# A change to a kernel

A Trainium2 kernel in raw Bass. Each change is traced through the code before it is run; then its result is given, and at the end why.

## The inputs

From the reference program:

~~~python
D_MODEL = 1024
BATCH = 1
SEQ = 256
DEPTH = 1
CHUNK = 64
EPS = 1e-6
A_HEADS = 16
A_HEAD_DIM = 64
A_WIDTH = A_HEADS * A_HEAD_DIM
LEFT_CHUNKS = 8
BAND = (LEFT_CHUNKS + 1) * CHUNK
REL_CLIP = 128
SSM_INNER = 2 * D_MODEL
SSM_HEAD_DIM = 64
SSM_HEADS = SSM_INNER // SSM_HEAD_DIM
SSM_GROUPS = 4
SSM_HPG = SSM_HEADS // SSM_GROUPS
SSM_STATE = 128
CONV_WIDTH = 4
CONV_CH = SSM_INNER + 2 * SSM_GROUPS * SSM_STATE
DT_MIN = 0.001
DT_MAX = 0.1
MEM_LEN = 256
X_HEADS = 4
X_HEAD_DIM = 256
X_WIDTH = X_HEADS * X_HEAD_DIM
N_BRANCH = 3
IN_SPLITS = (
    A_WIDTH,
    2 * A_WIDTH,
    3 * A_WIDTH,
    3 * A_WIDTH + SSM_INNER,
    3 * A_WIDTH + SSM_INNER + CONV_CH,
    3 * A_WIDTH + SSM_INNER + CONV_CH + SSM_HEADS,
    3 * A_WIDTH + SSM_INNER + CONV_CH + SSM_HEADS + X_WIDTH,
)
IN_COLS = 3 * A_WIDTH + SSM_INNER + CONV_CH + SSM_HEADS + X_WIDTH + N_BRANCH * D_MODEL
N_EXPERTS = 32
TOP_K = 4
D_EXPERT = D_MODEL
SWIGLU_LIMIT = 7.0
SWIGLU_ALPHA = 1.702
~~~

The reference program's inputs, by name, type and shape:

~~~text
x: float32 [1, 256, 1024]
mem: float32 [1, 256, 1024]
norm_mix: float32 [1, 1024]
w_in: float32 [1, 1024, 12320]
a_q_gain: float32 [1, 64]
a_k_gain: float32 [1, 64]
a_rel_bias: float32 [1, 16, 257]
conv_w: float32 [1, 4, 3072]
conv_b: float32 [1, 3072]
dt_bias: float32 [1, 32]
a_log: float32 [1, 32]
d_skip: float32 [1, 32]
ssm_norm: float32 [1, 2048]
norm_mem: float32 [1, 1024]
w_mem_kv: float32 [1, 1024, 2048]
x_q_gain: float32 [1, 256]
x_k_gain: float32 [1, 256]
w_br_a: float32 [1, 1024, 1024]
w_br_b: float32 [1, 2048, 1024]
w_br_c: float32 [1, 1024, 1024]
w_out: float32 [1, 1024, 1024]
norm_ffn: float32 [1, 1024]
w_router: float32 [1, 1024, 32]
b_router: float32 [1, 32]
w_gate: float32 [1, 32, 1024, 1024]
b_gate: float32 [1, 32, 1024]
w_up: float32 [1, 32, 1024, 1024]
b_up: float32 [1, 32, 1024]
w_down: float32 [1, 32, 1024, 1024]
b_down: float32 [1, 32, 1024]
~~~

## The kernel

This version passes the check below. Parts that the changes do not touch are left out, as marked.

~~~python
from contextlib import ExitStack
import concourse.bass as bass
from concourse import mybir
P = 128
F32 = mybir.dt.float32
F32R = mybir.dt.float32r
BF16 = mybir.dt.bfloat16
I32 = mybir.dt.int32
U32 = mybir.dt.uint32
ALU = mybir.AluOpType
ACT = mybir.ActivationFunctionType
AX = mybir.AxisListType.X
EPS = 1e-6
D = 1024
T = 256
TT = T // P
KC = D // P
NB = 512
# ... lines 19 to 29 left out
EXPERTS, TOP_K = 32, 4
BLK = 64
PASSES = T // BLK
# ... lines 33 to 47 left out
QUARTERS = 4
UNITS = QUARTERS * len(BLOCKS)
# ... lines 50 to 61 left out
GEMM = block_groups()
GEMM_AT = {g: n for n, g in enumerate(GEMM)}
HEADS = [("a", h) for h in range(A_HEADS)] + [("x", h) for h in range(X_HEADS)]
def first(name, i=0):
    return QUARTERS * BLOCK_AT[(name, i)]
def block_end(name, i):
    return first(name, 2 * i + 1 if name == "bb" else i) + QUARTERS
def schedule():
    extra = [[] for _ in range(UNITS + 2)]
    def at(w, *step):
        extra[w].append(step)
    for n, (name, i) in enumerate(BLOCKS):
        if name == "bb":
# ... lines 75 to 81 stand in the diff
        w = first("xbc", i)
        at(w + 5, "conv", 2 * i)
# ... lines 84 to 91 left out
    for part in range(5):
# ... lines 93 to 124 left out
    for c2 in range(4):
# ... lines 126 to 133 left out
    at(first("bc", 1), "mergedT", 0)
    at(first("wo", 0) + 1, "mergedT", 1)
# ... lines 136 to 145 stand in the diff
        s.append(("gemm", name, i, w % QUARTERS, w))
        if w + SPLITS - 1 < UNITS:
# ... lines 148 to 153 left out
def misc_index():
    at, n = {}, 0
    for step in SCHED:
        at[step] = n
# ... lines 158 to 164 stand in the diff
def values_end(m):
    return MISC_AT[("values", m) + HEADS[m]] + 1
def ssm_end(u):
    return MISC_AT[("ssm", u, u // TT, u % TT)] + 1 + u % TT
def hybrid_block_kernel(nc, x, mem, g_mix, w_in, w_dt, a_gains, rel_rev, conv_w, conv_b, dt_bias, a_log, d_skip,
                        g_ssm, g_mem, w_mem_kv, x_gains, w_br_a, w_br_b, w_br_c, w_out, norm_ffn, w_router,
                        b_router, w_gate, b_gate, w_up, b_up, w_down, b_down, bias_dram, out):
    with ExitStack() as ctx:
        def sb(name, shape, dt=F32):
            return ctx.enter_context(nc.sbuf_tensor(name, shape, dt))
        sems = {}
        def sem(name):
            if name not in sems:
                sems[name] = ctx.enter_context(nc.semaphore(name))
            return sems[name]
        REGION = 2048
        N_REGIONS = 14
# ... lines 182 to 189 left out
        S = placed("regions", [P, N_REGIONS + 7, REGION], F32, 0)
# ... lines 191 to 193 left out
        def by_token(i):
            return S[:, i].rearrange("p (t d) -> p t d", t=TT)
        def by_channel(i):
            return S[:, i].rearrange("p (c t) -> p c t", c=KC)
        def split_pair(hi, lo):
            return [SR[:, r].rearrange("p (c t) -> p c t", c=KC) for r in (hi, lo)]
        x_sb, xn = by_token(0), by_token(7)
# ... lines 201 to 219 left out
        qx_raw, kx_raw, vx = by_token(12), by_token(13), by_token(2)
        kxT, qxT = by_channel(3), by_channel(6)
# ... lines 222 to 229 stand in the diff
        bias_parts = placed("bias_parts", [P, 3, D], BF16, WEIGHTS_END)
        sig = sb("sig", [P, TT, NB])
        ident = sb("ident", [P, P])
        upto = sb("upto", [P, P])
        after = sb("after", [P, P])
# ... lines 235 to 244 stand in the diff
        cb_sb = sb("cb_sb", [P, CONV_T])
        head_rows = sb("head_rows", [P, 4, SSM_HEADS])
        wdt_sb = S[:, 9, 0:KC * SSM_HEADS].rearrange("p (c h) -> p c h", c=KC)
        wr_sb = sb("wr_sb", [P, KC, EXPERTS])
        craw = sb("craw", [P, 2, 2, T + TAPS])
        work = sb("work", [P, 4, NB])
        tmp = sb("tmp", [P, 2, NB])
        cbm = sb("cbm", [P, 2, 384])
        stat = sb("stat", [P, 256])
# ... lines 254 to 257 left out
        sums = stat[:, 196:200].rearrange("p (b t) -> p b t", b=2)
        ss_m, rs_m = stat[:, 200:202], stat[:, 202:204]
        ss_y = stat[:, 49:57]
# ... lines 261 to 267 stand in the diff
        idxf = stat[:, 88:104].rearrange("p (t k) -> p t k", t=TT)
        e4 = stat[:, 104:112].rearrange("p (t k) -> p t k", t=TT)
        s4 = stat[:, 112:114]
        root_in, root_out = stat[:, 128:160], stat[:, 160:192]
        idx8 = sb("idx8", [P, TT, 8], U32)
        npass_i = sb("npass_i", [1, 1], I32)
        upto_r = sb("upto_r", [P, P], F32R)
        ones_r = sb("ones_r", [P, P], F32R)
        chosen_r = sb("chosen_r", [P, TT, EXPERTS], F32R)
# ... lines 277 to 282 left out
        logits = rt[:, 0].rearrange("p (t e) -> p t e", t=TT)
        wts = rt[:, 1].rearrange("p (t e) -> p t e", t=TT)
        part = rt[:, 2].rearrange("p (t e) -> p t e", t=TT)
        chosen = chosen_r[:].bitcast(F32)
        g_sb, u_sb, sg_sb, gu_sb = (work[:, k] for k in range(4))
        act_sb, actT = tmp[:, 0], tmp[:, 1].rearrange("p (c j) -> p c j", c=4)
        yb, xgT = sig[:, 0], sig[:, 1].rearrange("p (c j) -> p c j", c=KC)
        spare = craw[:].rearrange("p a b t -> p (a b t)")
        pick = sb("pick", [P, BLK], BF16)
        hot = spare[:, 64:64 + TT * BLK].rearrange("p (t j) -> p t j", t=TT)
# ... lines 293 to 295 left out
        NPAD = PASSES * EXPERTS + 1
        place4 = tables[:, 0:TT * NPAD].rearrange("p (t i) -> p t i", t=TT)
        weight4 = tables[:, 260:260 + TT * PASSES * EXPERTS].rearrange("p (t i) -> p t i", t=TT)
        picks = tables[:, 520:520 + PASSES * EXPERTS]
        matches = work[:, 2, 0:TT * TOP_K * EXPERTS].rearrange("p (t k e) -> p t k e", t=TT, k=TOP_K)
        matched = work[:, 3, 0:TT * TOP_K * EXPERTS].rearrange("p (t k e) -> p t k e", t=TT, k=TOP_K)
        ps = ctx.enter_context(nc.psum_tensor("ps", [P, 8, NB], F32))
# ... lines 303 to 308 stand in the diff
        bias_landed = [sem(f"bias_landed{k}") for k in range(4)]
        hi_ready, lo_ready, lo_ready_pool = sem("rounded"), sem("rest_by_vector"), sem("rest_by_pool")
        unit_used = sem("quarter_used")
# ... lines 312 to 315 left out
        e_used = [sem(f"expert_used{k}") for k in range(SLOTS)]
        def place(r, k):
            return (r * LOADS + k) % SLOTS, (r * LOADS + k) // SLOTS
        MISC_END = MISC_AT["end"]
        GEMM_END = len(GEMM)
        def pool_rests(n):
            return n // QUARTERS
        def quarter(w):
            m = w // 2
            return halves[:, m % HALVES, 2 * (w % 2):2 * (w % 2) + 2], splits[:, w % SPLITS, 0], splits[:, w % SPLITS, 1]
# ... lines 326 to 338 left out
        def interleaved(v):
            return v.rearrange("q (p c) -> q c p", c=4)
# ... lines 341 to 346 left out
        def _(sp):
# ... lines 348 to 368 left out
            for m in range(2 * len(BLOCKS)):
# ... lines 370 to 377 left out
                if m == 2 * BLOCK_AT[("gc", 0)]:
                    sp.wait_ge(unit_used, first("mv", 1) + 4)
                    expert_load(0, 0)
                    sp.wait_ge(misc_ready, values_end(A_HEADS + X_HEADS - 1))
                    expert_load(0, 1)
                if m == 2 * BLOCK_AT[("bc", 1)]:
                    sp.wait_ge(unit_used, first("ba", 1) + 4)
                    expert_load(0, 2)
# ... lines 386 to 392 stand in the diff
                if m == 2 * BLOCK_AT[("wo", 0)]:
# ... lines 394 to 396 left out
            sp.wait_ge(lo_ready, UNITS - pool_rests(UNITS))
            sp.wait_ge(lo_ready_pool, pool_rests(UNITS))
# ... lines 399 to 411 left out
            sp.wait_ge(sem("passes_known"), 1)
# ... lines 413 to 424 left out
        def _(pool):
# ... lines 426 to 436 left out
            small = sem("small_landed")
            pool.dma_start(cw_sb[:], conv_w).then_inc(small, 16)
            pool.dma_start(cb_sb[:], conv_b).then_inc(small, 16)
            pool.dma_start(wdt_sb, w_dt.rearrange("(c p) n -> p c n", p=P)).then_inc(small, 16)
            pool.dma_start(gmem_sb[:], g_mem).then_inc(small, 16)
# ... lines 442 to 451 stand in the diff
                    w = step[1]
                    raw, hi, lo = quarter(w)
                    pool.wait_ge(hi_ready, w + 1)
                    pool.tensor_tensor(lo, raw, hi.bitcast(F32), ALU.subtract).then_inc(lo_ready_pool, 1)
                elif kind == "xdt":
# ... lines 457 to 467 left out
                    if part < 4 and part % 2 == 0:
                        ins = pool.tensor_tensor(heads(xdt[t]), heads(xs[t]), by_head(dt_sb[:, t]), ALU.mult)
                    elif part < 4:
                        pool.wait_ge(sem("xdt_ready"), 5 * half + part)
                        ins = pool.tensor_tensor(heads(xs[t]), heads(xs[t]), by_head(head_rows[:, 2]), ALU.mult)
                    else:
                        pool.wait_ge(exp_taken, 1)
                        pool.wait_ge(sem("xdt_ready"), 5 * half + 1)
                        ins = pool.tensor_tensor(heads(fx), heads(xdt[0]), by_head(decays[:, 0]), ALU.mult)
# ... lines 477 to 492 left out
        def _(act):
            roots = [0]
            def root(width):
                roots[0] += 1
                act.wait_ge(sem("variance"), roots[0])
                act.activation(root_out[:, 0:width], root_in[:, 0:width], ACT.Sqrt).then_inc(sem("root_ready"), 1)
# ... lines 499 to 512 left out
            for step in SCHED:
# ... lines 514 to 549 left out
                elif kind == "take" and step[1] == "wo":
                    i = step[2]
                    cols = slice(i * NB, (i + 1) * NB)
# ... lines 553 to 560 stand in the diff
                    name, i = step[1:]
                    cols = slice(i * NB, (i + 1) * NB)
# ... lines 563 to 660 left out
                elif kind == "ssm":
                    u, g, t = step[1:]
                    act.wait_ge(sem("gated"), u + 1)
                    if u:
# ... lines 665 to 679 stand in the diff
                with act.Fori(0, EXPERTS) as e:
                    i = b * EXPERTS + e
                    act.wait_ge(sem("g_ready"), i + 1)
                    act.activation(sg_sb, g_sb, ACT.Sigmoid, scale=ALPHA).then_inc(sem("sg_ready"), 1)
                    act.wait_ge(sem("hot_wT_ready"), i + 1)
                    act.activation(hot_wT, ps[:, D_BANK, 0:T].rearrange("p (t j) -> p t j", t=TT),
                                   ACT.Copy).then_inc(sem("scatter_ready"), 1)
# ... lines 687 to 695 stand in the diff
            def link(ins):
                chain[0] += 1
                ins.then_inc(sem("vector_chain"), 1)
                dve.wait_ge(sem("vector_chain"), chain[0])
            misc = [0]
            roots = [0]
            def group():
# ... lines 703 to 724 stand in the diff
            rstd(rs_x, ss_x, D)
# ... lines 726 to 731 left out
            for step in SCHED:
                kind = step[0]
                if kind in ("yT", "memT"):
                    pair, gain = (ybT, gssm_sb) if kind == "yT" else (memT, gmem_sb)
                    for k in range(MISC_GROUPS[kind]):
                        b = group()
                        dve.wait_ge(sem(kind + "_rounded"), 2 * (MISC_GROUPS[kind] * step[1] + k) + 2)
                        for j in range(2):
                            c = 2 * (MISC_GROUPS[kind] * step[1] + k) + j
                            ins = dve.scalar_tensor_tensor(out=pair[1][:, c], in0=ps[:, b, j * T:(j + 1) * T],
# ... lines 742 to 745 left out
                                ins.then_inc(sem("vector_chain"), 1)
                                dve.wait_ge(sem("vector_chain"), chain[0])
# ... lines 748 to 823 left out
                        dve.tensor_reduce(mx[:, t:t + 1], sc[:, lo:hi], AX, ALU.max).then_inc(sem("vector_chain"), 1)
                    dve.wait_ge(sem("vector_chain"), chain[0])
# ... lines 826 to 871 left out
                                ins.then_inc(sem("vector_chain"), 1)
                        dve.wait_ge(sem("vector_chain"), chain[0])
# ... lines 874 to 917 left out
                        .then_inc(sem("vector_chain"), 1)
                    dve.tensor_tensor(cbm[:, g % 2, P:2 * P], ps[:, b, 2 * P:3 * P], upto[:], ALU.mult)\
                        .then_inc(sem("vector_chain"), 1)
                    dve.tensor_copy(cbm[:, g % 2, 2 * P:3 * P], ps[:, b, P:2 * P]).then_inc(misc_taken, 1)
                    dve.wait_ge(sem("vector_chain"), chain[0])
# ... lines 923 to 948 left out
                elif kind == "bias":
# ... lines 950 to 953 left out
                    else:
                        dve.wait_ge(sem("bias_split"), 5 * n + turn)
                    if turn % 2 == 0:
                        ins = dve.tensor_copy(cut, raw)
                    else:
                        col = EXPERTS * (turn // 2 + 1) - 1
# ... lines 960 to 965 stand in the diff
                    for t in range(TT):
                        v = xs[t].rearrange("p (g d) -> p g d", d=GW)
                        dve.tensor_tensor(v, v, ss_y[:, t * GROUPS:(t + 1) * GROUPS].unsqueeze(2)
                                          .to_broadcast([P, GROUPS, GW]), ALU.mult).then_inc(sem("y_normed"), 1)
                elif kind == "take" and step[1] == "wo":
                    i = step[2]
# ... lines 972 to 990 stand in the diff
                    for h in range(2):
                        cols = slice(i * NB, (i + 1) * NB)
                        src = tmp[:, br % 2]
                        if (name, i) == ("bc", 1):
                            n = GEMM_AT[(name, i, h)]
                            dve.wait_ge(unit_used, block_end(name, i))
# ... lines 997 to 1008 left out
                        else:
                            link(dve.tensor_tensor(src, src, sig[:, h], ALU.mult))
# ... lines 1011 to 1073 stand in the diff
                with dve.Fori(0, EXPERTS // ROUND) as j_:
                    j = b_ * (EXPERTS // ROUND) + j_
# ... lines 1076 to 1081 stand in the diff
                            dve.tensor_scalar(hot_w[:, t], iota2[:], place4[:, t, bass.ds(i, 1)],
                                              weight4[:, t, bass.ds(i, 1)], ALU.is_equal, ALU.mult)\
                                .then_inc(sem("hot_w_ready"), 1)
                        dve.wait_ge(sem("gather_ready"), i + 1)
# ... lines 1086 to 1094 left out
                        dve.wait_ge(sem("u_ready"), i + 1)
                        dve.wait_ge(sem("gu_ready"), i + 1)
# ... lines 1097 to 1102 stand in the diff
                for h in range(2):
                    dve.wait_ge(sem("sums_ready"), 2 * t + h + 1)
                    cols = slice(h * NB, (h + 1) * NB)
# ... lines 1106 to 1108 left out
        def _(pe):
            misc = [0]
            def group():
                n = misc[0]
                misc[0] += 1
                if n >= 3:
                    pe.wait_ge(misc_taken, n - 2)
                return MISC_BANKS[n % 3]
# ... lines 1117 to 1120 left out
            def turn(dst, src):
                return pe.transpose(dst, src, ident[:])
            def by_columns(src, c2):
                b = group()
                for j in range(2):
                    for t in range(TT):
                        last = turn(ps[:, b, j * T + t * P:j * T + (t + 1) * P],
                                    src(t)[:, (2 * c2 + j) * P:(2 * c2 + j + 1) * P])
                last.then_inc(misc_ready, 1)
            def three_passes(out, lhs, rhs, start, stop):
# ... lines 1131 to 1136 stand in the diff
                kind = step[0]
# ... lines 1138 to 1142 left out
                elif kind == "gemm":
# ... lines 1144 to 1153 left out
                    if needs:
                        pe.wait_ge(misc_taken, MISC_AT[needs] + MISC_GROUPS[needs[0]])
                    if w < QUARTERS:
# ... lines 1157 to 1163 stand in the diff
                            if name == "xbc":
                                for j in range(2):
                                    cols = slice((2 * h + j) * P, (2 * h + j + 1) * P)
# ... lines 1167 to 1169 left out
                            else:
                                kk = k + KC * (i % 2) if name == "bb" else k
# ... lines 1172 to 1178 stand in the diff
                    name = step[1]
# ... lines 1180 to 1269 left out
                elif kind == "ssm":
# ... lines 1271 to 1283 left out
                    last.then_inc(misc_ready, 1)
                elif kind == "yT":
                    pe.wait_ge(sem("y_normed"), TT)
# ... lines 1287 to 1326 stand in the diff
                    for h in range(2):
                        rows = slice(64 * h, 64 * h + 64)
                        last = pe.matmul(ps[:, ACC[2 * t + h], :], hot_wT[rows, t], yb[rows], start=False, stop=False,
# ... lines 1330 to 1342 stand in the diff
                with pe.Fori(0, EXPERTS // ROUND) as j_:
# ... lines 1344 to 1350 stand in the diff
                            pe.wait_ge(e_landed[slot], (j * TURNS + turns + 1) * 16)
                            for c in range(KC // 2):
                                for h in range(2):
                                    last = pe.matmul(ps[64 * h:64 * h + 64, bank, :], xgT[:, k % 2 * 4 + c],
                                                     eslots[slot][:, c, h * NB:(h + 1) * NB],
                                                     start=(k % 2 == 0 and c == 0), stop=(k % 2 == 1 and c == 3),
# ... lines 1357 to 1362 stand in the diff
                                              start=False, stop=False, skip_group_check=True)
# ... lines 1364 to 1372 left out
                        pe.wait_ge(sem("hot_ready"), i * TT + 2 * TT)
# ... lines 1374 to 1394 left out
    src = {k: np.asarray(v) for k, v in inputs.items()}
# ... lines 1396 to 1423 left out
~~~

## The check

Each version is built for the chip and then run in the instruction-level simulator with its race detector on. The run must end, and the outputs must be finite and agree with the reference within bounds. A version can fail by a data race, a semaphore race, a deadlock, NaN or inf, wrong values, a read of memory that it has not written, or a refusal by the build. The simulator fills memory that was never written with NaN and refuses most reads of bytes that still belong to an earlier tile. The race detector takes semaphore waits and drains, with what follows from them, as order. Queue order serves between TensorE's matmuls and transposes, except in the row-tile case below; on another engine it does not order a compute instruction's write after an earlier compute instruction's read, whatever the distance. It also counts as data races, when nothing orders them, two engines on one PSUM bank and 32-partition quadrant, reads included; two matmuls from different row tiles of one tiling mode into one bank and quadrant; and two Pool instructions in which different Q7 cores both read or both write the same 16 partitions, the cores being counted from each operand's start partition. A wait on an engine's compute instruction covers its earlier compute instructions. Most reads of SBUF or PSUM bytes last written under another tensor's name are refused, padding included.

## Change 1, to the kernel above

~~~diff
--- before.py
+++ after.py
@@ -75,7 +75,8 @@
             if i % 2 == 0:
                 continue
             i = i // 2
-        at(4 * n + 4, "take", name, i)
+        if (name, i) != ("wo", 1):
+            at(4 * n + 4, "take", name, i)
         if name in ("bb", "ba", "bc"):
             at(4 * n + (4 if (name, i) == ("bc", 1) else 5), "merge", name, i)
     for i in range(6):
@@ -136,10 +137,8 @@
     for n in range(3):
         for part in range(5):
             at(first("gc", 0) + 2 + 8 * n + part, "bias", n, part)
-    for i in range(2):
-        w = first("wo", i) + QUARTERS + (1 if i == 0 else 0)
-        at(w, "outT", i)
-        at(w + 1, "logits", i)
+    at(first("wo", 1) + 1, "outT")
+    at(first("wo", 1) + 2, "logits")
     s = [("hT",)] + [("split", w) for w in range(SPLITS - 1)]
     for w in range(UNITS):
         name, i = BLOCKS[w // QUARTERS]
@@ -158,7 +157,9 @@
         n += MISC_GROUPS.get(step[0], 0)
         if step[0] == "ssm":
             n += 1 + step[3]
-    at["places"], at["end"] = n, n + 1
+    at["tail"] = n
+    at["places"] = n + TT
+    at["end"] = n + 2 * TT
     return at
 MISC_AT = misc_index()
 N_UNITS = GROUPS * TT
@@ -222,8 +223,8 @@
         ycT = split_pair(7, 12)
         merged = by_token(5)
         mergedT = split_pair(1, 6)
-        h2, h2T = by_token(12), by_channel(5)
-        gain2, bias_raw = S[:, 4, 0:D], S[:, 4, D:2 * D]
+        h2, xT = by_token(12), by_channel(5)
+        bias_raw = S[:, 4, D:2 * D]
         eslots = [S[:, a:a + 2].rearrange("p a (c n) -> p (a c) n", n=D) for a in (10, 2, 8, 13, 15, 17, 19, 6)]
         bias4 = placed("bias4", [P, 4, T], F32, WEIGHTS_END)
         wdt_r = placed("wdt_r", [P, 2, KC, SSM_HEADS], F32R, WEIGHTS_END + 4 * T)
@@ -235,10 +236,13 @@
         ones = S[:, 13, 0:P]
         iota_i = sb("iota_i", [P, BLK], I32)
         iota_j = sb("iota_j", [P, BLK])
+        iota1 = sb("iota1", [P, BLK])
         iota2 = sb("iota2", [P, 2, BLK])
         steps_b = sb("steps_b", [P, PASSES])
         gmem_sb = sb("gmem_sb", [P, KC])
         gssm_sb = sb("gssm_sb", [P, INNER // P])
+        gain2_sb = sb("gain2_sb", [P, KC])
+        gain2_rows = sb("gain2_rows", [P, KC])
         ag_sb = sb("ag_sb", [P, 2])
         xg_sb = sb("xg_sb", [P, 4])
         cw_sb = sb("cw_sb", [P, CONV_T, TAPS])
@@ -261,7 +265,6 @@
         ss_2 = stat[:, 57:59]
         ss_part = stat[:, 204:208]
         rs_2 = stat[:, 59:61]
-        rs_for_act = stat[:, 208:210]
         npass_f, cmax = stat[:, 61:62], stat[:, 62:63]
         over = stat[:, 64:68]
         mx8 = stat[:, 72:88].rearrange("p (t k) -> p t k", t=TT)
@@ -303,6 +306,7 @@
         GEMM_BANKS, EXP_BANK, MISC_BANKS = (0, 1, 2, 3), 7, (4, 5, 6)
         ACC, G_BANK, U_BANK, X_BANK, D_BANK = (0, 1, 2, 3), 4, 5, 6, 7
         gemm_taken = sem("gemm_taken")
+        gain2_landed = sem("gain2_landed")
         misc_ready, misc_taken = sem("misc_ready"), sem("misc_taken")
         exp_ready, exp_taken = sem("exp_ready"), sem("exp_taken")
         landed = [sem(f"half_landed{k}") for k in range(HALVES)]
@@ -386,7 +390,6 @@
                 if m == 2 * BLOCK_AT[("wo", 1)]:
                     sp.wait_ge(unit_used, first("gc", 1) + 4)
                     sp.dma_start(x_sb, x.rearrange("a (t p) d -> p (a t) d", p=P)).then_inc(sem("x_again"), 16)
-                    sp.dma_start(gain2, norm_ffn.partition_broadcast(P)).then_inc(sem("gain2_landed"), 16)
                 if m == 2 * BLOCK_AT[("gc", 1)]:
                     sp.wait_ge(unit_used, first("ba", 1) + 4)
                     bias_load(0)
@@ -442,10 +445,13 @@
             pool.dma_start(gssm_sb[:], g_ssm).then_inc(small, 16)
             pool.dma_start(ag_sb[:], a_gains).then_inc(small, 16)
             pool.dma_start(xg_sb[:], x_gains).then_inc(small, 16)
-            pool.dma_start(wr_sb[:].rearrange("p (h c) n -> p h c n", h=2),
-                           w_router.rearrange("(h p c) n -> p h c n", h=2, p=P)).then_inc(small, 16)
+            pool.dma_start(wr_sb[:], w_router.rearrange("(c p) n -> p c n", p=P)).then_inc(small, 16)
             for j, row in enumerate((dt_bias, a_log, d_skip, b_router)):
                 pool.dma_start(head_rows[:, j], row.partition_broadcast(P)).then_inc(small, 16)
+            pool.dma_start(gain2_sb[:], norm_ffn.rearrange("(c p) -> p c", p=P),
+                           allow_slow_non_contiguous=True).then_inc(gain2_landed, 16)
+            pool.dma_start(gain2_rows[:].rearrange("p (h c) -> p h c", h=2),
+                           norm_ffn.rearrange("(h p c) -> p h c", h=2, p=P)).then_inc(gain2_landed, 16)
             for step in SCHED:
                 kind = step[0]
                 if kind == "split" and step[1] % QUARTERS == QUARTERS - 1:
@@ -553,8 +559,6 @@
                     for h in range(2):
                         act.wait_ge(gemm_taken, GEMM_AT[("wo", i, h)] + 1)
                         act.wait_ge(sem("br_merged"), 12)
-                        if i:
-                            act.wait_ge(sem("out_squares"), h + 1)
                         act.activation(tmp[:, h], x_sb[:, h, cols], ACT.Square, accum_out=ss_part[:, 2 * i + h:2 * i + h + 1])\
                             .then_inc(sem("out_squares"), 1)
                 elif kind == "take" and step[1:] != ("bc", 1):
@@ -665,15 +669,19 @@
                         act.wait_ge(sem("y_squares"), u)
                     act.activation(sq_junk, xs[t][:, g * GW:(g + 1) * GW], ACT.Square,
                                    accum_out=ss_y[:, t * GROUPS + g:t * GROUPS + g + 1]).then_inc(sem("y_squares"), 1)
-            root(TT)
-            act.wait_ge(sem("second_norm"), 1)
-            act.wait_ge(misc_ready, MISC_AT["places"])
             for t in range(TT):
-                act.activation(h2[:, t], h2[:, t], ACT.Copy, scale=rs_for_act[:, t:t + 1]).then_inc(sem("h2_ready"), 1)
+                act.wait_ge(gemm_taken, GEMM_AT[("wo", 1, t)] + 1)
+                act.wait_ge(sem("out_squares"), TT + t)
+                act.activation(tmp[:, t], x_sb[:, t, NB:2 * NB], ACT.Square, accum_out=ss_part[:, TT + t:TT + t + 1])\
+                    .then_inc(sem("out_squares"), 1)
+                root(1)
+                act.wait_ge(sem("second_norm"), t + 1)
+                for h in range(2):
+                    cols = slice(h * NB, (h + 1) * NB)
+                    act.activation(h2[:, t, cols].rearrange("q (c p) -> q c p", c=4), interleaved(x_sb[:, t, cols]),
+                                   ACT.Copy, scale=rs_2[:, t:t + 1]).then_inc(sem("h2_ready"), 1)
             act.wait_ge(sem("top_shifted"), 1)
             act.activation(e4, e4, ACT.Exp).then_inc(sem("top_exp"), 1)
-            act.wait_ge(sem("gather_ready"), 1)
-            act.activation(xgT.rearrange("p c j -> p (c j)"), ps[:, X_BANK, :], ACT.Copy).then_inc(sem("xg_ready"), 1)
             act.wait_ge(sem("passes_known"), 1)
             n_pass = act.value_load(npass_i[0:1, 0:1], min_val=1, max_val=PASSES)
             with act.Fori(0, n_pass) as b:
@@ -687,9 +695,6 @@
                     act.wait_ge(sem("actT_out"), i + 1)
                     act.activation(actT.rearrange("p c j -> p (c j)"), ps[:, G_BANK, :], ACT.Copy)\
                         .then_inc(sem("actT_ready"), 1)
-                    act.wait_ge(sem("gather_ready"), i + 2)
-                    act.activation(xgT.rearrange("p c j -> p (c j)"), ps[:, X_BANK, :], ACT.Copy)\
-                        .then_inc(sem("xg_ready"), 1)
         @block.vector
         def _(dve):
             chain = [0]
@@ -703,22 +708,28 @@
                 misc[0] += 1
                 dve.wait_ge(misc_ready, misc[0])
                 return MISC_BANKS[(misc[0] - 1) % 3]
-            def rstd(dst, src, width):
+            def variance(dst, src, width):
                 roots[0] += 1
+                dve.tensor_scalar(root_in[:, 0:dst.shape[1]], src, 1.0 / width, EPS, ALU.mult, ALU.add)\
+                    .then_inc(sem("variance"), 1)
+            def inverse_root(dst):
                 n = dst.shape[1]
                 v, r = root_in[:, 0:n], root_out[:, 0:n]
-                dve.tensor_scalar(v, src, 1.0 / width, EPS, ALU.mult, ALU.add).then_inc(sem("variance"), 1)
                 dve.wait_ge(sem("root_ready"), roots[0])
                 link(dve.reciprocal(dst, r))
                 link(dve.tensor_tensor(r, dst, v, ALU.mult))
                 link(dve.tensor_tensor(r, r, dst, ALU.mult))
                 link(dve.tensor_scalar(r, r, -0.5, 1.5, ALU.mult, ALU.add))
-                link(dve.tensor_tensor(dst, dst, r, ALU.mult))
+                return dve.tensor_tensor(dst, dst, r, ALU.mult)
+            def rstd(dst, src, width):
+                variance(dst, src, width)
+                link(inverse_root(dst))
             dve.wait_ge(sem("masks"), 3)
             dve.tensor_copy(upto_r[:], upto[:]).then_inc(sem("vector_side"), 1)
             dve.tensor_copy(ones_r[:], ones).then_inc(sem("vector_side"), 1)
             dve.wait_ge(sem("iota"), 1)
             link(dve.tensor_copy(iota_j[:], iota_i[:]))
+            dve.tensor_scalar(iota1[:], iota_j[:], 1.0, None, ALU.add).then_inc(sem("vector_side"), 1)
             dve.tensor_copy(iota2[:], iota_j[:].unsqueeze(1).to_broadcast([P, 2, BLK])).then_inc(sem("vector_side"), 1)
             dve.tensor_scalar(steps_b[:], iota_j[:, 0:PASSES], float(BLK), None, ALU.mult).then_inc(sem("vector_side"), 1)
             dve.wait_ge(sem("row_squares"), 2)
@@ -960,6 +971,12 @@
                         ins = dve.scalar_tensor_tensor(out=raw, in0=cut, scalar=after[0:96, col:col + 1], in1=raw,
                                                        op0=ALU.mult, op1=ALU.subtract)
                     ins.then_inc(sem("bias_split"), 1)
+                    if (n, turn) == (2, 1):
+                        for p in range(PASSES):
+                            for r in range(3):
+                                rows = slice(EXPERTS * r, EXPERTS * (r + 1))
+                                dve.tensor_copy(picks[rows, p * EXPERTS:(p + 1) * EXPERTS], ident[rows, rows])\
+                                    .then_inc(sem("picks_ready"), 1)
                 elif kind == "ynorm":
                     dve.wait_ge(sem("y_squares"), N_UNITS)
                     rstd(ss_y, ss_y, GW)
@@ -972,19 +989,17 @@
                     cols = slice(i * NB, (i + 1) * NB)
                     dve.wait_ge(unit_used, block_end("wo", i))
                     dve.wait_ge(sem("x_again"), 16)
-                    dve.wait_ge(sem("gain2_landed"), 16)
                     for h in range(2):
                         n = GEMM_AT[("wo", i, h)]
                         dve.tensor_tensor(x_sb[:, h, cols], x_sb[:, h, cols], ps[:, GEMM_BANKS[n % 4], :], ALU.add)\
                             .then_inc(gemm_taken, 1)
-                        dve.wait_ge(gemm_taken, n + 1)
-                        dve.tensor_tensor(h2[:, h, cols].rearrange("q (c p) -> q c p", c=4),
-                                          interleaved(x_sb[:, h, cols]), interleaved(gain2[:, cols]), ALU.mult)\
-                            .then_inc(sem("out_scaled"), 1)
+                    dve.wait_ge(gain2_landed, 32)
+                    dve.tensor_tensor(wr_sb[:], wr_sb[:], gain2_sb[:].unsqueeze(2).to_broadcast([P, KC, EXPERTS]),
+                                      ALU.mult).then_inc(sem("router_scaled"), 1)
                 elif kind == "outT":
-                    for c2 in range(2 * step[1], 2 * step[1] + 2):
+                    for c2 in range(2):
                         b = group()
-                        dve.tensor_copy(h2T[:, 2 * c2:2 * c2 + 2], ps[:, b, :].rearrange("p (c t) -> p c t", c=2))\
+                        dve.tensor_copy(xT[:, 2 * c2:2 * c2 + 2], ps[:, b, :].rearrange("p (c t) -> p c t", c=2))\
                             .then_inc(misc_taken, 1)
                 elif kind == "merge":
                     name, i = step[1:]
@@ -1011,63 +1026,93 @@
                             dve.tensor_tensor(merged[:, h, cols], merged[:, h, cols], src, ALU.add)\
                                 .then_inc(sem("br_merged"), 1)
                         br += 1
-            dve.wait_ge(sem("out_squares"), 2 * TT)
-            link(dve.tensor_tensor(ss_2, ss_part[:, 0:2], ss_part[:, 2:4], ALU.add))
-            rstd(rs_2, ss_2, D)
-            dve.tensor_copy(rs_for_act, rs_2).then_inc(sem("second_norm"), 1)
-            dve.wait_ge(exp_ready, 2 + 2 * N_UNITS)
-            for t in range(TT):
+            across = [P, TOP_K, EXPERTS]
+            def add_out(t):
+                n = GEMM_AT[("wo", 1, t)]
+                if t == 0:
+                    dve.wait_ge(sem("wo_first_tile"), 1)
+                else:
+                    dve.wait_ge(unit_used, UNITS)
+                dve.tensor_tensor(x_sb[:, t, NB:2 * NB], x_sb[:, t, NB:2 * NB], ps[:, GEMM_BANKS[n % 4], :], ALU.add)\
+                    .then_inc(gemm_taken, 1)
+            def take_xT(t):
+                b = group()
+                dve.tensor_copy(xT[:, 4:8, t * P:(t + 1) * P], ps[:, b, :].rearrange("p (c t) -> p c t", c=4))\
+                    .then_inc(misc_taken, 1)
+            def norm_begin(t):
+                dve.wait_ge(sem("out_squares"), TT + t + 1)
+                link(dve.tensor_tensor(ss_2[:, t:t + 1], ss_part[:, t:t + 1], ss_part[:, TT + t:TT + t + 1], ALU.add))
+                variance(rs_2[:, t:t + 1], ss_2[:, t:t + 1], D)
+            def choose(t):
+                inverse_root(rs_2[:, t:t + 1]).then_inc(sem("second_norm"), 1)
+                dve.wait_ge(sem("second_norm"), t + 1)
+                dve.wait_ge(sem("logits_ready"), t + 1)
                 dve.scalar_tensor_tensor(out=logits[:, t], in0=ps[:, EXP_BANK, t * EXPERTS:(t + 1) * EXPERTS],
                                          scalar=rs_2[:, t:t + 1], in1=head_rows[:, 3], op0=ALU.mult, op1=ALU.add)\
-                    .then_inc(exp_taken, 1)
-            dve.wait_ge(exp_taken, 1 + 2 * N_UNITS + TT)
-            for t in range(TT):
-                chain[0] += 1
-                dve.max(mx8[:, t], logits[:, t]).then_inc(sem("vector_chain"), 1)
-            dve.wait_ge(sem("vector_chain"), chain[0])
+                    .then_inc(sem("logits_taken"), 1)
+                dve.wait_ge(sem("logits_taken"), t + 1)
+                link(dve.max(mx8[:, t], logits[:, t]))
+                link(dve.max_index(idx8[:, t], mx8[:, t], logits[:, t]))
+                link(dve.tensor_copy(idxf[:, t], idx8[:, t]))
+                link(dve.tensor_tensor(matches[:, t], iota_j[:, 0:EXPERTS].unsqueeze(1).to_broadcast(across),
+                                       idxf[:, t, 0:TOP_K].unsqueeze(2).to_broadcast(across), ALU.is_equal))
+                with nc.allow_low_precision(reason="sums of zeros and ones"):
+                    dve.tensor_reduce(chosen_r[:, t], matches[:, t].rearrange("p k e -> p e k"), AX, ALU.add)\
+                        .then_inc(sem("chosen_ready"), 1)
+            def find_first(t):
+                b = group()
+                dve.wait_ge(sem("chosen_ready"), t + 1)
+                dve.tensor_tensor(part[:, t], ps[:, b, 0:EXPERTS], chosen[:, t], ALU.mult).then_inc(misc_taken, 1)
+                dve.wait_ge(misc_taken, misc[0])
+                dve.tensor_scalar(hot[:, t], iota1[:], part[:, t, 0:1], None, ALU.is_equal)\
+                    .then_inc(sem("hot_ready"), 1)
+            def find(i):
+                for t in range(TT):
+                    dve.tensor_scalar(hot[:, t], iota_j[:], place4[:, t, bass.ds(i, 1)], None, ALU.is_equal)\
+                        .then_inc(sem("hot_ready"), 1)
+            def take_gathered(n):
+                dve.wait_ge(sem("gather_ready"), n)
+                dve.tensor_tensor(xgT, ps[:, X_BANK, :].rearrange("p (c j) -> p c j", c=KC),
+                                  gain2_rows[:].unsqueeze(2).to_broadcast([P, KC, BLK]), ALU.mult)\
+                    .then_inc(sem("xg_ready"), 1)
+            add_out(0)
+            take_xT(0)
+            norm_begin(0)
+            choose(0)
+            add_out(1)
+            take_xT(1)
+            norm_begin(1)
+            find_first(0)
+            choose(1)
             dve.tensor_tensor(e4, mx8[:, :, 0:TOP_K], mx8[:, :, 0:1].to_broadcast([P, TT, TOP_K]), ALU.subtract)\
                 .then_inc(sem("top_shifted"), 1)
-            for t in range(TT):
-                chain[0] += 1
-                dve.max_index(idx8[:, t], mx8[:, t], logits[:, t]).then_inc(sem("vector_chain"), 1)
-            dve.wait_ge(sem("vector_chain"), chain[0])
-            link(dve.tensor_copy(idxf, idx8[:]))
-            across = [P, TT, TOP_K, EXPERTS]
-            link(dve.tensor_tensor(matches, iota_j[:, 0:EXPERTS].unsqueeze(1).unsqueeze(1).to_broadcast(across),
-                                   idxf[:, :, 0:TOP_K].unsqueeze(3).to_broadcast(across), ALU.is_equal))
-            link(dve.tensor_reduce(part, matches.rearrange("p t k e -> p t e k"), AX, ALU.add))
-            dve.tensor_copy(chosen_r[:], part).then_inc(sem("chosen_ready"), 1)
+            find_first(1)
+            dve.wait_ge(sem("counts_ready"), 1)
+            b = MISC_BANKS[(misc[0] - 1) % 3]
+            dve.tensor_reduce(cmax, ps[:, b, 64:64 + EXPERTS], AX, ALU.max).then_inc(sem("counts_taken"), 1)
+            dve.wait_ge(sem("counts_taken"), 1)
+            link(dve.tensor_scalar(over, steps_b[:], cmax, None, ALU.is_lt))
+            link(dve.tensor_reduce(npass_f, over, AX, ALU.add))
+            dve.tensor_copy(npass_i[:], npass_f[0:1, :]).then_inc(sem("passes_known"), 1)
+            take_gathered(1)
+            dve.memset(yb, 0.0).then_inc(sem("yb_ready"), 1)
             dve.wait_ge(sem("top_exp"), 1)
             link(dve.tensor_reduce(s4, e4, AX, ALU.add))
             link(dve.reciprocal(s4, s4))
             link(dve.tensor_tensor(e4, e4, s4.unsqueeze(2).to_broadcast([P, TT, TOP_K]), ALU.mult))
-            link(dve.tensor_tensor(matched, matches, e4.unsqueeze(3).to_broadcast(across), ALU.mult))
+            for t in range(TT):
+                chain[0] += 1
+                dve.tensor_tensor(matched[:, t], matches[:, t], e4[:, t].unsqueeze(2).to_broadcast(across), ALU.mult)\
+                    .then_inc(sem("vector_chain"), 1)
+            dve.wait_ge(sem("vector_chain"), chain[0])
             link(dve.tensor_reduce(wts, matched.rearrange("p t k e -> p t e k"), AX, ALU.add))
-            def find(i):
-                for t in range(TT):
-                    dve.tensor_scalar(hot[:, t], iota_j[:], place4[:, t, bass.ds(i, 1)], None, ALU.is_equal)\
-                        .then_inc(sem("hot_ready"), 1)
-            b = group()
-            dve.wait_ge(sem("chosen_ready"), 1)
-            link(dve.tensor_tensor(part, ps[:, b, 0:64].rearrange("p (t e) -> p t e", t=TT), chosen, ALU.mult))
-            dve.tensor_reduce(cmax, ps[:, b, 64:64 + EXPERTS], AX, ALU.max).then_inc(misc_taken, 1)
+            chain[0] += 1 + 2 * PASSES
+            dve.memset(place4[:, :, PASSES * EXPERTS:NPAD], -1.0).then_inc(sem("vector_chain"), 1)
             for p in range(PASSES):
                 cols = slice(p * EXPERTS, (p + 1) * EXPERTS)
-                link(dve.tensor_scalar(place4[:, :, cols], part, -1.0 - BLK * p, None, ALU.add))
-                if p == 0:
-                    find(0)
-            dve.wait_ge(misc_taken, misc[0])
-            link(dve.tensor_scalar(over, steps_b[:], cmax, None, ALU.is_lt))
-            link(dve.tensor_reduce(npass_f, over, AX, ALU.add))
-            dve.tensor_copy(npass_i[:], npass_f[0:1, :]).then_inc(sem("passes_known"), 1)
-            dve.memset(yb, 0.0).then_inc(sem("yb_ready"), 1)
-            link(dve.memset(place4[:, :, PASSES * EXPERTS:NPAD], -1.0))
-            for p in range(PASSES):
-                cols = slice(p * EXPERTS, (p + 1) * EXPERTS)
-                link(dve.tensor_copy(weight4[:, :, cols], wts))
-                for r in range(3):
-                    rows = slice(EXPERTS * r, EXPERTS * (r + 1))
-                    link(dve.tensor_copy(picks[rows, cols], ident[rows, rows]))
+                dve.tensor_scalar(place4[:, :, cols], part, -1.0 - BLK * p, None, ALU.add).then_inc(sem("vector_chain"), 1)
+                dve.tensor_copy(weight4[:, :, cols], wts).then_inc(sem("vector_chain"), 1)
+            dve.wait_ge(sem("vector_chain"), chain[0])
             dve.wait_ge(sem("passes_known"), 1)
             n_pass = dve.value_load(npass_i[0:1, 0:1], min_val=1, max_val=PASSES)
             with dve.Fori(0, n_pass) as b_:
@@ -1076,6 +1121,8 @@
                     for r in range(ROUND):
                         i = j * ROUND + r
                         (slot_g, turn_g), (slot_u, turn_u), (slot_d, turn_d) = place(r, 1), place(r, 3), place(r, 5)
+                        if r == 0:
+                            dve.wait_ge(sem("picks_ready"), 3 * PASSES)
                         dve.tensor_copy(pick[0:96], picks[0:96, bass.ds(i, 1)].to_broadcast([96, BLK]))\
                             .then_inc(sem("pick_ready"), 1)
                         for t in range(TT):
@@ -1097,6 +1144,7 @@
                         dve.scalar_tensor_tensor(out=act_sb.rearrange("q (c p) -> q c p", c=4),
                                                  in0=interleaved(u_sb), scalar=1.0, in1=interleaved(gu_sb),
                                                  op0=ALU.add, op1=ALU.mult).then_inc(sem("act_ready"), 1)
+                        take_gathered(i + 2)
                         dve.wait_ge(e_used[slot_d], j * TURNS + turn_d + 1)
                         dve.tensor_copy(yb, ps[:, D_BANK, :]).then_inc(sem("yb_ready"), 1)
             for t in range(TT):
@@ -1131,6 +1179,11 @@
                 pe.matmul(out, lhs[0], rhs[0], start=start, stop=False, skip_group_check=True)
                 pe.matmul(out, lhs[1], rhs[0], start=False, stop=False, skip_group_check=True)
                 return pe.matmul(out, lhs[0], rhs[1], start=False, stop=stop, skip_group_check=True)
+            def router(t, half):
+                for c in range(4 * half, 4 * half + 4):
+                    last = pe.matmul(ps[:, EXP_BANK, t * EXPERTS:(t + 1) * EXPERTS], xT[:, c, t * P:(t + 1) * P],
+                                     wr_sb[:, c], start=(c == 0 and t == 0), stop=(c == KC - 1), skip_group_check=True)
+                return last
             pe.wait_ge(sem("masks"), 3)
             n = 0
             for step in SCHED:
@@ -1157,7 +1210,8 @@
                         pe.wait_ge(misc_taken, MISC_AT[("hT",)] + q + 1)
                     if opens and n >= 4:
                         pe.wait_ge(gemm_taken, n - 2)
-                    for h in range(2):
+                    last_block = (name, i) == ("wo", 1)
+                    for h in range(1 if last_block else 2):
                         b = GEMM_BANKS[(n + h) % 4]
                         for c in range(2):
                             k = 2 * q + c
@@ -1172,7 +1226,10 @@
                                 tok = slice(h * P, (h + 1) * P)
                                 last = three_passes(ps[:, b, :], (lhs[0][:, kk, tok], lhs[1][:, kk, tok]),
                                                     (hi[:, c], lo[:, c]), opens and c == 0, closes and c == 1)
-                    last.then_inc(unit_used, 1)
+                    if not last_block:
+                        last.then_inc(unit_used, 1)
+                    elif closes:
+                        last.then_inc(sem("wo_first_tile"), 1)
                     if closes:
                         n += 2
                 elif kind == "headT":
@@ -1287,40 +1344,73 @@
                     for c2 in range(2 * step[1], 2 * step[1] + 2):
                         by_columns(lambda t: xs[t], c2)
                 elif kind == "outT":
-                    pe.wait_ge(sem("out_scaled"), 2 * step[1] + 2)
-                    for c2 in range(2 * step[1], 2 * step[1] + 2):
-                        by_columns(lambda t: h2[:, t], c2)
+                    pe.wait_ge(gemm_taken, GEMM_AT[("wo", 0, 1)] + 1)
+                    for c2 in range(2):
+                        by_columns(lambda t: x_sb[:, t], c2)
                 elif kind == "logits":
-                    pe.wait_ge(misc_taken, MISC_AT[("outT", step[1])] + 2)
+                    pe.wait_ge(misc_taken, MISC_AT[("outT",)] + 2)
+                    pe.wait_ge(sem("router_scaled"), 1)
                     pe.wait_ge(exp_taken, 1 + 2 * N_UNITS)
                     for t in range(TT):
-                        for c in range(4 * step[1], 4 * step[1] + 4):
-                            last = pe.matmul(ps[:, EXP_BANK, t * EXPERTS:(t + 1) * EXPERTS],
-                                             h2T[:, c, t * P:(t + 1) * P], wr_sb[:, c], start=(c == 0 and t == 0),
-                                             stop=(c == KC - 1), skip_group_check=True)
-                    if step[1] == 1:
-                        last.then_inc(exp_ready, 1)
+                        router(t, 0)
                 elif kind == "mergedT":
                     pe.wait_ge(sem("br_merged"), 10 + 2 * step[1])
                     for c2 in range(2 * step[1], 2 * step[1] + 2):
                         by_columns(lambda t: merged[:, t], c2)
+            def second_tile(q):
+                w = first("wo", 1) + q
+                hi, lo = quarter(w)[1:]
+                b = GEMM_BANKS[GEMM_AT[("wo", 1, 1)] % 4]
+                for c in range(2):
+                    k = 2 * q + c
+                    last = three_passes(ps[:, b, :], (mergedT[0][:, k, P:T], mergedT[1][:, k, P:T]),
+                                        (hi[:, c], lo[:, c]), k == 0, k == KC - 1)
+                last.then_inc(unit_used, 1)
+            def turn_out(t):
+                b = group()
+                pe.wait_ge(gemm_taken, GEMM_AT[("wo", 1, t)] + 1)
+                for c in range(4):
+                    last = turn(ps[:, b, c * P:(c + 1) * P], x_sb[:, t, (4 + c) * P:(5 + c) * P])
+                last.then_inc(misc_ready, 1)
+            def last_logits(t):
+                pe.wait_ge(misc_taken, MISC_AT["tail"] + t + 1)
+                router(t, 1).then_inc(sem("logits_ready"), 1)
+            def gather(t0=0, t1=TT):
+                for t in range(t0, t1):
+                    for c in range(KC):
+                        last = pe.matmul(ps[:, X_BANK, c * BLK:(c + 1) * BLK], h2[:, t, c * P:(c + 1) * P], hot[:, t],
+                                         start=(t == 0 and c == 0), stop=(t == TT - 1), skip_group_check=True)
+                if t1 == TT:
+                    last.then_inc(sem("gather_ready"), 1)
+            second_tile(0)
+            turn_out(0)
+            second_tile(1)
+            last_logits(0)
+            second_tile(2)
+            second_tile(3)
+            turn_out(1)
+            b = group()
             pe.wait_ge(sem("chosen_ready"), 1)
+            pe.matmul(ps[:, b, 0:EXPERTS], upto_r[:], chosen_r[:, 0], start=True, stop=True).then_inc(misc_ready, 1)
+            last_logits(1)
             b = group()
-            pe.matmul(ps[:, b, 0:EXPERTS], upto_r[:], chosen_r[:, 0], start=True, stop=True)
-            pe.matmul(ps[:, b, EXPERTS:2 * EXPERTS], upto_r[:], chosen_r[:, 1], start=True, stop=False)
-            pe.matmul(ps[:, b, EXPERTS:2 * EXPERTS], ones_r[:], chosen_r[:, 0], start=False, stop=True)
-            for t in range(TT):
-                last = pe.matmul(ps[:, b, 64:64 + EXPERTS], ones_r[:], chosen_r[:, t], start=(t == 0), stop=(t == 1))
-            last.then_inc(misc_ready, 1)
+            pe.matmul(ps[:, b, 0:EXPERTS], ones_r[:], chosen_r[:, 0], start=True, stop=False, skip_group_check=True)
+            pe.matmul(ps[:, b, 64:64 + EXPERTS], ones_r[:], chosen_r[:, 0], start=False, stop=False, skip_group_check=True)
             pe.wait_ge(gemm_taken, GEMM_END)
             for bank in ACC:
                 pe.matmul(ps[:, bank, 0:1], ident[:], after[:, P - 1:P], start=True, stop=False, skip_group_check=True)
-            def gather():
-                for c in range(KC):
-                    for t in range(TT):
-                        last = pe.matmul(ps[:, X_BANK, c * BLK:(c + 1) * BLK], h2[:, t, c * P:(c + 1) * P], hot[:, t],
-                                         start=(t == 0), stop=(t == TT - 1))
-                last.then_inc(sem("gather_ready"), 1)
+            pe.wait_ge(sem("hot_ready"), 1)
+            pe.wait_ge(sem("h2_ready"), 2)
+            pe.wait_ge(misc_taken, MISC_AT["places"] + 1)
+            gather(0, 1)
+            pe.wait_ge(sem("chosen_ready"), 2)
+            pe.matmul(ps[:, b, 0:EXPERTS], upto_r[:], chosen_r[:, 1], start=False, stop=True, skip_group_check=True)\
+                .then_inc(misc_ready, 1)
+            pe.matmul(ps[:, b, 64:64 + EXPERTS], ones_r[:], chosen_r[:, 1], start=False, stop=True, skip_group_check=True)\
+                .then_inc(sem("counts_ready"), 1)
+            pe.wait_ge(sem("hot_ready"), 2)
+            pe.wait_ge(sem("h2_ready"), 4)
+            gather(1, 2)
             def scatter(n, signal=None):
                 pe.wait_ge(sem("yb_ready"), n + 1)
                 for t in range(TT):
@@ -1330,13 +1420,11 @@
                                          skip_group_check=True)
                         if signal is not None:
                             last.then_inc(signal, 1)
-            pe.wait_ge(sem("hot_ready"), TT)
             pe.wait_ge(sem("hot_wT_zero"), 1)
-            pe.wait_ge(sem("h2_ready"), TT)
             pe.wait_ge(misc_taken, MISC_END)
-            gather()
+            pe.wait_ge(sem("counts_taken"), 1)
             pe.wait_ge(sem("bias_split"), 15)
-            pe.wait_ge(exp_taken, 1 + 2 * N_UNITS + TT)
+            pe.wait_ge(sem("logits_taken"), TT)
             pe.wait_ge(sem("passes_known"), 1)
             n_pass = pe.value_load(npass_i[0:1, 0:1], min_val=1, max_val=PASSES)
             with pe.Fori(0, n_pass) as b_:
@@ -1344,7 +1432,6 @@
                     j = b_ * (EXPERTS // ROUND) + j_
                     for r in range(ROUND):
                         i = j * ROUND + r
-                        pe.wait_ge(sem("pick_ready"), i + 1)
                         pe.wait_ge(sem("xg_ready"), i + 1)
                         for k in range(4):
                             bank, (slot, turns) = (G_BANK, U_BANK)[k // 2], place(r, k)
@@ -1357,6 +1444,7 @@
                                                      skip_group_check=True)
                             last.then_inc(e_used[slot], 1)
                             if k % 2 == 0:
+                                pe.wait_ge(sem("pick_ready"), i + 1)
                                 for h in range(2):
                                     pe.matmul(ps[64 * h:64 * h + 64, bank, :], pick[0:96],
                                               bias_parts[0:96, k // 2, h * NB:(h + 1) * NB],
~~~

### Trace

1. Hunks in order.
- Schedule: the take of ("wo",1) is dropped; one "outT" at first("wo",1)+1 and one "logits" at +2.
- `misc_index`: tail = n, places = n+2, end = n+4.
- `h2T` is renamed `xT` (region 5); `gain2` is removed.
- New SBUF: `iota1`, `gain2_sb`, `gain2_rows`; `rs_for_act` is removed; new semaphore handle `gain2_landed`.
- SP: the gain2 DMA goes. Pool: `wr_sb` in "(c p)" layout; two DMAs on `gain2_landed`.
- ACT: per-tile tail (Square, root, h2 Copy); both `xgT` copies and their `gather_ready` waits go.
- DVE: `rstd` is split; `picks` moves to bias step (2,1); `wr_sb` is scaled; new tail; `take_gathered` reads X_BANK (6).
- PE: `router`, `second_tile`, `turn_out`, split `gather`, split count matmuls; the `pick_ready` wait moves.

2. Misc groups and banks. With N = MISC_AT["tail"], both engines call `group()` in the same order: turn_out(0) is N, turn_out(1) is N+1, first places N+2, second places N+3. Four groups agree with end = N+4. The passing code had one places group at its own n and two outT steps, as groups 2+2, so old n = N+2 if outT counts two. MISC_GROUPS is left out; `MISC_AT[("outT",)] + 2` and the two-trip loop assume two. Group N+3 has bank `MISC_BANKS[(N+3) % 3]`, that is N mod 3. X_BANK is 6, which is MISC_BANKS[2].

3. Can `gather(0, 1)` hit the open group N+3? It runs with `start=(t == 0 and c == 0)` on bank 6 between the opening matmuls of group N+3 and their closing ones. The Trainium skill, "PSUM — Partial Sum Buffer", states that a first matmul clears the written-bits of the whole bank on the quadrants written. If N mod 3 = 2, the gather would overwrite columns 0:32 and 64:96 of that bank, and the places would be wrong. The wait before it is `misc_taken >= MISC_AT["places"] + 1` = N+3, which frees groups up to N+2. That frees bank 6 when N+1 or N+2 holds it, so N mod 3 = 1 or 0 is safe. N is a sum over lines left out, so this cannot be decided from the printed lines.

4. Accumulation flags. Group N+3: `start=True` on columns 0:32 clears the bank; columns 64:96 with `start=False` overwrite; the later two matmuls add. In `router`, only (t=0, c=0) starts. Tile 1, c=0 finds clear bits and overwrites, and halves 4..7 add, with no other write to bank 7 between. Gather: c=1..7 at t=0 overwrite, t=1 adds, and each loop trip restarts the bank. The sums come out right.

5. Bank 7, PE against DVE. `choose(0)` reads columns 0:32 and increments `logits_taken`. `last_logits(1)` writes columns 32:64 with no wait on `logits_taken`. It follows `pe.wait_ge(sem("chosen_ready"), 1)`, and that increment sits on a later DVE instruction of `choose(0)`, which covers the read. `choose(1)` waits `logits_ready >= 2`. The loop's D_BANK use follows `logits_taken >= TT`.

6. Bank of group N+3, PE against DVE. PE issues
`pe.matmul(ps[:, b, 0:EXPERTS], upto_r[:], chosen_r[:, 1], ...).then_inc(misc_ready, 1)`
and directly after it
`pe.matmul(ps[:, b, 64:64 + EXPERTS], ones_r[:], chosen_r[:, 1], ...).then_inc(sem("counts_ready"), 1)`.
The first raises `misc_ready` to N+4. On DVE, `find_first(1)` calls `group()`, which waits `misc_ready >= N+4`, then `chosen_ready >= 2`, and reads `ps[:, b, 0:EXPERTS]`. Is that read ordered with the second matmul? `chosen_ready` is DVE's own count. `dve.wait_ge(sem("counts_ready"), 1)` comes only after `find_first(1)`. No earlier DVE wait can cover the second matmul, since it is issued after the one that releases the read. In the other direction, PE has no wait between the two matmuls, so the write does not follow the read. Both cover 128 partitions of bank b. The same skill page states that two engines on one bank and quadrant collide even at disjoint columns, and the check counts this as a data race. In the passing code, `misc_ready` sat on the last matmul of the bank. This is a PSUM bank conflict, and it holds for any value of N.

7. Build legality. The `tensor_reduce` into float32r `chosen_r` stands under `allow_low_precision`; the Trainium skill does not say whether such an output is accepted. The `gain2_sb` DMA has one-element runs, 8 per partition, with `allow_slow_non_contiguous=True`. The `gain2_rows` DMA has the form of the old `wr_sb` load with runs of 4. `take_gathered` has one PSUM input, shape [128, 8, 64] on all three operands. The `picks` copies start at partitions 0, 32, 64, same on input and output. Added SBUF is 256 + 32 + 32 bytes per partition before padding.

8. Semaphores that come before step 6's place. `gain2_landed`: two DMAs, one wait at 32, the full count. `variance` and `root_ready`: DVE counts two tail roots, ACT calls `root(1)` twice. `out_squares`: wo0 gives 2; ACT waits 2 then 3, and DVE waits 3 then 4. `unit_used` keeps four increments for the last block, now from `second_tile`, reaching UNITS for `add_out(1)`. `gemm_taken` is incremented by `add_out` in order, and `wo_first_tile` reaches 1 at q=3. `wr_sb` is scaled once, as only the take with i=0 remains.

9. Deadlock in the tail? Splits of the last block need `unit_used` from earlier blocks: split w+SPLITS-1 is issued at step w, and its wait is in lines left out. `turn_out(0)` waits on `add_out(0)`, which needs only `wo_first_tile`. `last_logits(0)` waits N+1 from `take_xT(0)`. `add_out(1)` follows `second_tile(3)`, and PE asks for `chosen_ready` only after that. `gather(0, 1)` needs `hot_ready >= 1` and N+3, both from `find_first(0)`. The printed lines show no cycle.

10. Reuse of SBUF. `xT` shares region 5 with `merged`; its writes follow outT transposes, which PE queues after mergedT. `root_in` in `norm_begin(1)` is rewritten after the linked reads in `inverse_root`, the last reader of `v` being linked. `rs_2[:, t]` reaches ACT through `second_norm`. `h2` (region 12, ycT lo) is written by ACT behind `gemm_taken` of wo1, which follows PE's bc reads. The placement of `tables`, and so whether the earlier `picks` write meets live bytes, is left out. Likewise the waits around `xgT` in the loop are partly left out.

11. Values. h2 is now x·rs, interleaved so that position (h, c, p) holds channel 512h+4p+c; `gain2_rows[p, 4h+c]` holds the same channel. `xT` and `wr_sb` both use channel 128c+p. `iota1 == part` equals the old `iota_j == part - 1`. The arithmetic agrees.

12. Weighing. The printed lines show no refusal by the build and no deadlock. The conflict in step 6 is unordered on every schedule and is met in the tail, before the expert loop and before any output. The possible clash of step 3 rests on an unseen count. The forecast is a data race between DVE's read in `find_first(1)` and PE's `counts_ready` matmul on one PSUM bank.

Verdict before the run: it fails with a data race (chance of passing: 6 in 100).

### Result

The version failed with a data race.

~~~text
PsumBankConflict: PSUM bank conflict (core 0): DVE READ(ps) and the earlier PE WRITE(ps) both use PSUM bank 4, partitions 0-31, and nothing orders them: the earlier instruction is PE instruction #2639 and engine DVE is only synchronized with PE instructions through #2638.
Prior Instruction I-6494 :  PE Matmult out=[dt.float32@ps_set+2112:[[4096, 128], [1, 32]]] in=[dt.float32r@chosen_r_set+32:[[64, 128], [1, 32]], dt.float32r@ones_r_set:[[128, 128], [1, 128]]] start_tensor_calc=False stop_tensor_calc=True tile_size=(128, 128) tile_position=(0, 0)  update:S[counts_ready]++1
Current Instruction I-3083 : DVE TensorTensor wait:S[chosen_ready]>=2 out=[dt.float32@rt_set+160:[[192, 128], [1, 32]]] in=[dt.float32@ps_set+2048:[[4096, 128], [1, 32]], dt.float32@chosen_r_set+32:[[64, 128], [1, 32]]] op=AluOpType.mult  update:S[misc_taken]++1
~~~

## Trying a fix

Step 6 found this fault. The message's DVE TensorTensor is `find_first(1)`, synchronized with PE only through #2638, the `misc_ready` matmul; #2639 is the `counts_ready` matmul in bank 4. DVE's wait on `counts_ready` has to precede that read; PE's split signals can stay.

~~~diff
--- before.py
+++ after.py
@@ -1087,6 +1087,6 @@
             dve.tensor_tensor(e4, mx8[:, :, 0:TOP_K], mx8[:, :, 0:1].to_broadcast([P, TT, TOP_K]), ALU.subtract)\
                 .then_inc(sem("top_shifted"), 1)
+            dve.wait_ge(sem("counts_ready"), 1)
             find_first(1)
-            dve.wait_ge(sem("counts_ready"), 1)
             b = MISC_BANKS[(misc[0] - 1) % 3]
             dve.tensor_reduce(cmax, ps[:, b, 64:64 + EXPERTS], AX, ALU.max).then_inc(sem("counts_taken"), 1)
~~~

The read now follows both closing matmuls, and PE returns to bank 4 only after `MISC_END` and `counts_taken`. The counts matmul needs only signals DVE or ACT gives without `find_first(1)`, so no cycle arises. Bank 4 for group N+3 also puts bank 6 on the released group N+2, so the gather is clear. What remains is a hidden fault in left-out waits or in the placement of `tables`; a pass is likelier. Chance of passing: 80 in 100.

The patched version passed the check.

The run confirms that DVE's `counts_ready` wait before `find_first(1)` orders the read behind both closing matmuls, and no second fault showed in the simulator; the patched version was not run on a chip. This cures the fault and keeps every part of the change. The overlap that it rules out, of the read in `find_first(1)` with the `counts_ready` matmul on bank 4, was the fault itself. Putting `misc_ready` on PE's last matmul into that bank would be another place to mend it.

## Why change 1 failed

The rule that decides the case comes from the message and from the Trainium skill, "PSUM — Partial Sum Buffer": two engines on one bank and quadrant collide even at disjoint columns, giving an error status and mostly wrong reads. On a chip the fault would show whenever the two accesses overlap in time. Before the change, `last.then_inc(misc_ready, 1)` sat on the bank's last matmul, so the wait in `group()` covered all the writes to it.

The trace in hindsight. Step 6 decided it. Step 2's "so old n = N+2" rests on the left-out `MISC_GROUPS`, as the step itself says. The doubt of step 3 is settled: group N+3 uses bank 4, so N mod 3 = 0 and the gather on bank 6 misses it. The float32r reduce of step 7 builds. Steps 9 and 10 rested in part on left-out lines; the patched version shows no simulator fault there.

To carry over. When a "ready" increment is moved or split among matmuls that share a PSUM bank, check that every read or write of that bank and quadrant by another engine is ordered with each matmul into it, not just with the one writing its columns: either the access waits for the matmul, or the matmul waits for the access.
